# PSUM bank reassignment for the PE clock-keeping transposes and for the first expert pair's slot gather and pick transpose

A Trainium2 kernel in raw Bass, reviewed for correctness before it was run.

## The reference

~~~python
import jax, jax.numpy as jnp
from jax import lax
import numpy as np
D_MODEL = 1024
BATCH = 1
SEQ = 512
DEPTH = 1
HEAD_DIM = 64
A_Q_HEADS = 8
A_KV_HEADS = 2
A_GROUP = A_Q_HEADS // A_KV_HEADS
B_GROUPS = ((128, 1), (512, 4), (2048, 16))
B_HEADS_PER_GROUP = 4
B_HEADS = B_HEADS_PER_GROUP * len(B_GROUPS)
GRID_W = 64
ROPE_THETA = 10000.0
Q_BLOCK = 128
N_EXPERTS = 16
EXPERT_FF = 1024
EC_CAPACITY_FACTOR = 2
NORM_EPS = 1e-6
NEG_INF = -1e30
A_Q_W = A_Q_HEADS * HEAD_DIM
A_KV_W = A_KV_HEADS * HEAD_DIM
B_W = B_HEADS * HEAD_DIM
B_OUT_W = B_HEADS_PER_GROUP * HEAD_DIM
N_IN = A_Q_W + 2 * A_KV_W + 3 * B_W + 2 * D_MODEL
kernel_name = "hybrid_gqa2drope_dilated_alibi_ecmoe"
def rms_norm(x, g):
    xf = x.astype(jnp.float32)
    y = xf * lax.rsqrt(jnp.mean(xf * xf, axis=-1, keepdims=True) + NORM_EPS)
    return (y * g.astype(jnp.float32)).astype(x.dtype)
def axial_rope_tables(seq):
    rows = seq // GRID_W
    row_id = jnp.repeat(jnp.arange(rows, dtype=jnp.float32), GRID_W)
    col_id = jnp.tile(jnp.arange(GRID_W, dtype=jnp.float32), rows)
    half = HEAD_DIM // 2
    inv_freq = 1.0 / (ROPE_THETA ** (jnp.arange(0, half, 2, dtype=jnp.float32) / half))
    ang_r = row_id[:, None] * inv_freq[None, :]
    ang_c = col_id[:, None] * inv_freq[None, :]
    return (jnp.cos(ang_r)[:, None, :], jnp.sin(ang_r)[:, None, :],
            jnp.cos(ang_c)[:, None, :], jnp.sin(ang_c)[:, None, :])
def _rotate(x, cos, sin):
    n = x.shape[-1] // 2
    x1, x2 = x[..., :n], x[..., n:]
    return jnp.concatenate([x1 * cos - x2 * sin, x2 * cos + x1 * sin], axis=-1)
def apply_axial_rope(x, tables):
    cos_r, sin_r, cos_c, sin_c = tables
    xf = x.astype(jnp.float32)
    half = HEAD_DIM // 2
    out = jnp.concatenate([_rotate(xf[..., :half], cos_r, sin_r),
                           _rotate(xf[..., half:], cos_c, sin_c)], axis=-1)
    return out.astype(x.dtype)
def axial_gqa_attention(q, k, v, q_g, k_g):
    bsz, seq, _ = q.shape
    q = rms_norm(q.reshape(bsz, seq, A_Q_HEADS, HEAD_DIM), q_g)
    k = rms_norm(k.reshape(bsz, seq, A_KV_HEADS, HEAD_DIM), k_g)
    v = v.reshape(bsz, seq, A_KV_HEADS, HEAD_DIM)
    tables = axial_rope_tables(seq)
    q = apply_axial_rope(q, tables) * (HEAD_DIM ** -0.5)
    k = apply_axial_rope(k, tables)
    q = q.reshape(bsz, seq, A_KV_HEADS, A_GROUP, HEAD_DIM)
    def block(s0):
        qb = lax.dynamic_slice_in_dim(q, s0, Q_BLOCK, axis=1)
        s = jnp.einsum('bqkgd,bskd->bkgqs', qb, k).astype(jnp.float32)
        p = jax.nn.softmax(s, axis=-1).astype(v.dtype)
        return jnp.einsum('bkgqs,bskd->bqkgd', p, v)
    starts = jnp.arange(seq // Q_BLOCK, dtype=jnp.int32) * Q_BLOCK
    o = lax.map(block, starts)
    return jnp.moveaxis(o, 0, 1).reshape(bsz, seq, A_Q_W)
def dilated_window_attention(q, k, v):
    bsz, seq, _ = q.shape
    n_g = len(B_GROUPS)
    q = q.reshape(bsz, seq, n_g, B_HEADS_PER_GROUP, HEAD_DIM) * (HEAD_DIM ** -0.5)
    k = k.reshape(bsz, seq, n_g, B_HEADS_PER_GROUP, HEAD_DIM)
    v = v.reshape(bsz, seq, n_g, B_HEADS_PER_GROUP, HEAD_DIM)
    qs = [q[:, :, gi] for gi in range(n_g)]
    ks = [k[:, :, gi] for gi in range(n_g)]
    vs = [v[:, :, gi] for gi in range(n_g)]
    slopes = jnp.exp2(-8.0 * jnp.arange(1, B_HEADS + 1, dtype=jnp.float32) / B_HEADS)
    slopes = slopes.reshape(n_g, B_HEADS_PER_GROUP)
    def block(s0):
        t = s0 + jnp.arange(Q_BLOCK, dtype=jnp.int32)
        outs, lses = [], []
        for gi, (window, dil) in enumerate(B_GROUPS):
            n_side = window // (2 * dil)
            off = np.arange(-n_side, n_side + 1, dtype=np.int32) * dil
            idx = t[:, None] + jnp.asarray(off)[None, :]
            valid = (idx >= 0) & (idx < seq)
            idxc = jnp.clip(idx, 0, seq - 1)
            qb = lax.dynamic_slice_in_dim(qs[gi], s0, Q_BLOCK, axis=1)
            kg = ks[gi][:, idxc]
            vg = vs[gi][:, idxc]
            s = jnp.einsum('bqhd,bqkhd->bhqk', qb, kg).astype(jnp.float32)
            s = s - slopes[gi][:, None, None] * jnp.abs(jnp.asarray(off, jnp.float32))[None, None, :]
            s = jnp.where(valid[None, None], s, NEG_INF)
            lse = jax.nn.logsumexp(s, axis=-1)
            p = jnp.exp(s - lse[..., None]).astype(vg.dtype)
            outs.append(jnp.einsum('bhqk,bqkhd->bqhd', p, vg))
            lses.append(lse)
        w = jax.nn.softmax(jnp.stack(lses, axis=0), axis=0)
        w = jnp.swapaxes(w, 2, 3)[..., None]
        o = jnp.sum(jnp.stack(outs, axis=0).astype(jnp.float32) * w, axis=0)
        return o.astype(v.dtype)
    starts = jnp.arange(seq // Q_BLOCK, dtype=jnp.int32) * Q_BLOCK
    o = lax.map(block, starts)
    return jnp.moveaxis(o, 0, 1).reshape(bsz, seq, B_OUT_W)
def expert_choice_swiglu(h, w_router, w_gate, w_up, w_down):
    bsz, seq, dm = h.shape
    cap = EC_CAPACITY_FACTOR * seq // N_EXPERTS
    aff = jax.nn.softmax(jnp.einsum('bsd,de->bse', h, w_router).astype(jnp.float32), axis=-1)
    g, idx = lax.top_k(jnp.swapaxes(aff, 1, 2), cap)
    xin = jax.vmap(lambda hb, ib: hb[ib])(h, idx)
    a = jnp.einsum('becd,edf->becf', xin, w_gate)
    u = jnp.einsum('becd,edf->becf', xin, w_up)
    y = jnp.einsum('becf,efd->becd', jax.nn.silu(a) * u, w_down) * g[..., None].astype(h.dtype)
    return jax.vmap(lambda ib, yb: jnp.zeros((seq, dm), yb.dtype).at[ib.reshape(-1)].add(yb.reshape(-1, dm)))(idx, y)
def setup_inputs(seed: int = 0) -> dict:
    key = jax.random.key(seed)
    ks = jax.random.split(key, 16)
    f32 = jnp.float32
    nrm = lambda k, shape, fan_in: jax.random.normal(k, shape, f32) * (fan_in ** -0.5)
    gain = lambda k, shape: 1.0 + 0.02 * jax.random.normal(k, shape, f32)
    return {
        "x": jax.random.normal(ks[0], (BATCH, SEQ, D_MODEL), f32),
        "norm1_g": gain(ks[1], (DEPTH, D_MODEL)),
        "w_in": nrm(ks[2], (DEPTH, D_MODEL, N_IN), D_MODEL),
        "b_gates": 0.1 * jax.random.normal(ks[3], (DEPTH, 2 * D_MODEL), f32),
        "q_norm_g": gain(ks[4], (DEPTH, HEAD_DIM)),
        "k_norm_g": gain(ks[5], (DEPTH, HEAD_DIM)),
        "w_o_a": nrm(ks[6], (DEPTH, A_Q_W, D_MODEL), A_Q_W),
        "w_o_b": nrm(ks[7], (DEPTH, B_OUT_W, D_MODEL), B_OUT_W),
        "w_out": nrm(ks[8], (DEPTH, D_MODEL, D_MODEL), D_MODEL),
        "norm2_g": gain(ks[9], (DEPTH, D_MODEL)),
        "w_router": nrm(ks[10], (DEPTH, D_MODEL, N_EXPERTS), D_MODEL),
        "w_gate": nrm(ks[11], (DEPTH, N_EXPERTS, D_MODEL, EXPERT_FF), D_MODEL),
        "w_up": nrm(ks[12], (DEPTH, N_EXPERTS, D_MODEL, EXPERT_FF), D_MODEL),
        "w_down": nrm(ks[13], (DEPTH, N_EXPERTS, EXPERT_FF, D_MODEL), EXPERT_FF),
        "normf_g": gain(ks[14], (D_MODEL,)),
    }
def reference(x, norm1_g, w_in, b_gates, q_norm_g, k_norm_g, w_o_a, w_o_b, w_out,
              norm2_g, w_router, w_gate, w_up, w_down, normf_g):
    splits = np.cumsum([A_Q_W, A_KV_W, A_KV_W, B_W, B_W, B_W, D_MODEL])
    for l in range(DEPTH):
        h = rms_norm(x, norm1_g[l])
        z = jnp.einsum('bsd,dn->bsn', h, w_in[l])
        qa, ka, va, qb, kb, vb, ga, gb = jnp.split(z, splits, axis=-1)
        gate_a = jax.nn.sigmoid(ga + b_gates[l, :D_MODEL])
        gate_b = jax.nn.sigmoid(gb + b_gates[l, D_MODEL:])
        ya = jnp.einsum('bsc,cd->bsd', axial_gqa_attention(qa, ka, va, q_norm_g[l], k_norm_g[l]), w_o_a[l])
        yb = jnp.einsum('bsc,cd->bsd', dilated_window_attention(qb, kb, vb), w_o_b[l])
        x = x + jnp.einsum('bsc,cd->bsd', gate_a * ya + gate_b * yb, w_out[l])
        x = x + expert_choice_swiglu(rms_norm(x, norm2_g[l]), w_router[l], w_gate[l], w_up[l], w_down[l])
    return rms_norm(x, normf_g)
_drawn_inputs = setup_inputs
def setup_inputs(seed=0):
    import zlib
    import numpy as np
    out = dict(_drawn_inputs(seed))
    spreads = {}
    factors = {'norm1_g': 7.175,
     'b_gates': 7.675,
     'q_norm_g': 8.0,
     'k_norm_g': 8.0,
     'norm2_g': 3.278,
     'normf_g': 2.876}
    for name, (base, spread) in spreads.items():
        noise = np.random.default_rng([zlib.crc32(name.encode()), seed]).standard_normal(out[name].shape)
        drawn = base * np.exp(spread * noise) if base else spread * noise
        out[name] = __import__('jax').numpy.asarray(drawn.astype(out[name].dtype))
    for name, factor in factors.items():
        out[name] = (out[name] * factor).astype(out[name].dtype)
    return out
~~~

## The kernel before

This version failed with a data race:

~~~text
PsumBankConflict: PSUM bank conflict (core 0): DVE READ(psum) and the earlier PE WRITE(psum) both use PSUM bank 3, partitions 0-31, and nothing orders them: the earlier instruction is PE instruction #2418 and engine DVE is only synchronized with PE instructions through #2404. Two engines may not access one 2048-byte PSUM bank within the same 32-partition quadrant at the same time, reads included and whether or not their bytes overlap (here partitions 0-127 on PE and 0-127 on DVE): the bank is one single-ported RAM per partition and the hardware does not arbitrate. On trn2 the NEFF runs to completion and NRT reports TRAINIUM_NC_ERROR_TYPE_PSUM_COLLISION (NRT_EXEC_COMPLETED_WITH_ERR, code 1004), a colliding read can return corrupted data and a colliding Activation or DVE write is mostly dropped; measured for every pairing of a PE write, an Activation read or write and a DVE read or write in one block, clean across quadrants and across banks. Order the two with a semaphore wait, or put them on different banks. (neuron-cc's scheduler fences such pairs, in a pass concourse does not run; Tile serializes the accesses to each PSUM bank.)
Prior Instruction I-4271 :  PE Matmult out=[dt.float32@psum_set+1536:[[4096, 128], [1, 128]]] in=[dt.float32@ident_56_set:[[128, 128], [1, 128]], dt.float32@ident_56_set:[[128, 128], [1, 128]]] start_tensor_calc=True stop_tensor_calc=True is_transpose=True tile_size=(128, 128) tile_position=(0, 0) 
[cut]
~~~

Parts that the change does not touch are left out, as marked.

~~~python
import math
from contextlib import ExitStack
import numpy as np
import concourse.bass as bass
from concourse import mybir
ALU = mybir.AluOpType
ACT = mybir.ActivationFunctionType
F32 = mybir.dt.float32
F32R = mybir.dt.float32r
AX = mybir.AxisListType.X
P = 128
SEQ = 512
D = 1024
NT = SEQ // P
KC = D // P
HD = 64
A_HEADS, A_KV = 8, 2
B_GROUPS = ((128, 1), (512, 4), (2048, 16))
NG = len(B_GROUPS)
B_HPG = 4
B_HEADS = NG * B_HPG
A_Q_W, A_KV_W, B_W = A_HEADS * HD, A_KV * HD, B_HEADS * HD
NE = 16
FF = 1024
CAP = 2 * SEQ // NE
EPS = 1e-6
GRID_W = 64
ROPE_THETA = 10000.0
FAR = 1e32
HUGE = 3e38
KIB = 1024
COL_A = 0
COL_BQ = A_Q_W + 2 * A_KV_W
COL_BK = COL_BQ + B_W
COL_BV = COL_BK + B_W
COL_GA = COL_BV + B_W
COL_GB = COL_GA + D
RING = 4
SLOTS = 9
AHEAD = 11
SCALE = HD ** -0.5
SLOPES = [2.0 ** (-8.0 * (i + 1) / B_HEADS) for i in range(B_HEADS)]
# ... lines 43 to 50 left out
def encoder_block(nc, x, norm1_g, w_in, b_gates, q_norm_g, k_norm_g, w_o_a, w_o_b, w_out, norm2_g,
# ... lines 52 to 60 left out
    OA, OB = A_Q_W // P, B_HPG * HD // P
# ... lines 62 to 70 left out
    oT_lo = sb("oT_lo", [OA + OB, SEQ], 92, F32R)
    ident = sb("ident", [P], 104)
    small = sb("small", [256], 104.5)
    rope_t = sb("rope_t", [2, 2, NT, HD], 105.5)
# ... lines 75 to 114 left out
    HALF = KC // 2
# ... lines 116 to 141 left out
    with ExitStack() as ctx:
        def sem(name):
            return ctx.enter_context(nc.semaphore(name))
        psum = ctx.enter_context(nc.psum_tensor("psum", [P, 8, 512], F32))
# ... lines 146 to 150 left out
        pp = bank[0:4]
        tp = bank[4:8]
        ident_in = sem("ident_in")
        g1_in = sem("g1_in")
# ... lines 155 to 249 left out
        NA = A_HEADS * NT
        N_RES = D // P // 2 * NT
        RES0 = g_at[("res", 0, 0)]
        N_COL = 2 * NG * 2
        N_TOK = 6 * NT
# ... lines 255 to 264 left out
        HALVES = [(w, h, e) for e in range(2) for h in range(2) for w in (w_gate, w_up)]
        HALVES += [(w_down, h, e) for h in range(2) for e in range(2)]
        PAIRS = NE // 2
        def half_at(p, matrix, h, e):
            return len(HALVES) * p + HALVES.index((matrix, h, e))
        ONCE = {5: SLOTS, 7: SLOTS + 1}
# ... lines 271 to 280 left out
        A_FILL = [min(2 * NG * KC, (i + 1) * 2 * NG * KC // (NA - 1)) for i in range(NA)]
        B_FILL = [3, 6, 8, 8, 11, 14, 16, 16]
# ... lines 283 to 377 left out
        def _(pool):
            pool.memset(neg_half, -0.5).then_inc(neg_half_set, 1)
            pool.wait_ge(neg_half_set, 1)
            def power(sums, into, n, width, counted, done, first):
                pool.tensor_scalar(into, sums, 1.0 / width, EPS, ALU.mult, ALU.add).then_inc(counted, 1)
                pool.wait_ge(counted, first + 1)
                pool.tensor_tensor(into, into, neg_half[:, 0:n], ALU.pow).then_inc(done, 1)
            def rstd_of_x(c):
                pool.wait_ge(sumsq_done, c + 1)
# ... lines 387 to 403 left out
        def _(act_):
            act_.dma_start(ident[:, :], identity).then_inc(ident_in, 16)
            act_.dma_start(g1_row[:, :], norm1_g[0].partition_broadcast(P)).then_inc(g1_in, 16)
            def square_x(c):
# ... lines 408 to 457 left out
            def read_turned(c):
                for b in range(3):
                    n = 3 * c + b
                    act_.wait_ge(a_turned, n + 1)
                    src = tp[n % 4][:, :].rearrange("p (h i) -> p h i", i=P)
                    cols = slice(P * c, P * c + P)
                    if b < 2:
# ... lines 465 to 490 left out
            def read_probs(u):
# ... lines 492 to 496 left out
                last = act_.activation(pT[:, head % 2, :, cols],
                                       tp[(0, 3)[u % 2]][:, :].rearrange("p (k i) -> p k i", i=P), ACT.Copy)
                if u >= NA:
                    last = act_.activation(pT_dil[:, head % 2, :, cols],
                                           tp[1][:, 0:2 * P].rearrange("p (g i) -> p g i", i=P), ACT.Copy)
                last.then_inc(pT_done, 1)
            def read_o(i):
                act_.wait_ge(pv_done, i + 1)
                act_.activation(oT_hi[:, i, :], tp[2][:, :], ACT.Copy).then_inc(o_hi_done, 1)
            def high_col(g, hh):
                _, kind, grp, hp = col_groups[g]
# ... lines 508 to 586 left out
            def read_h2(c):
# ... lines 588 to 590 left out
                act_.activation(h2T[:, c % 2, 0:HALF, :],
                                tp[2 * (c % 2)][:, :].rearrange("p (k i) -> p k i", i=P), ACT.Copy)\
                    .then_inc(h2T_act_done, 1)
            def route_exp(c):
# ... lines 595 to 603 left out
                act_.wait_ge(slot_rstd_done, p + 1)
                cols = slice(SEQ * f, SEQ * f + SEQ)
                act_.activation(xin_of(p)[:, cols], bank[6 + f][:, :], ACT.Copy,
                                scale=slot_rstd[:, p % 2:p % 2 + 1]).then_inc(xin_read, 1)
            def copy_x2(c):
                act_.activation(x_gath[:, c, :], x2[:, c, :], ACT.Copy).then_inc(x_gath_done, 1)
            def sigmoid(i):
                wait_half_used(act_, half_at(i // 2, w_gate, 1, i % 2))
                if i >= 2:
                    act_.wait_ge(act_turned, i - 1)
                act_.activation(act[:, i % 2, :], bank[2 * (i % 2)][:, :], ACT.Sigmoid).then_inc(sig_done, 1)
            def read_act(i):
                act_.wait_ge(act_turned, i + 1)
                act_.activation(actT[:, i % 2, :, :],
                                bank[2 * (i % 2)][:, :].rearrange("p (k i) -> p k i", i=P),
                                ACT.Copy).then_inc(actT_done, 1)
            def high_y(p):
                wait_half_used(act_, half_at(p, w_down, 1, 1))
                act_.wait_ge(slot_aff_done, 2 * p + 2)
                if p:
                    act_.wait_ge(added, 8 * p)
                for f in range(2):
                    act_.activation(y_hi[:, SEQ * f:SEQ * f + SEQ], bank[4 + f][:, :], ACT.Copy,
                                    scale=slot_aff[:, p % 2:p % 2 + 1]).then_inc(y_hi_done, 1)
            read_xin(0, 0)
            read_xin(0, 1)
            for p in range(PAIRS):
                if p == PAIRS - 1:
                    act_.wait_ge(give_turned, PAIRS)
                    act_.dma_start(gf[:, :], normf_g.partition_broadcast(P)).then_inc(gf_in, 16)
                sigmoid(2 * p)
                if p == 0:
                    wait_half_used(act_, half_at(0, w_up, 0, 1))
                    for c in range(NT):
                        copy_x2(c)
                sigmoid(2 * p + 1)
                if p + 1 < PAIRS:
                    read_xin(p + 1, 0)
                read_act(2 * p)
                if p + 1 < PAIRS:
                    read_xin(p + 1, 1)
                read_act(2 * p + 1)
                high_y(p)
            for n in range(8):
                f, c = divmod(n, NT)
                cols = slice(SEQ * f, SEQ * f + SEQ)
                act_.wait_ge(added, 8 * (PAIRS - 1) + n + 1)
                act_.activation(fin[:, c, cols], x2[:, c, cols], ACT.Square,
                                accum_out=ssq_half[:, n:n + 1]).then_inc(ssq3, 1)
        @block.tensor
        def _(pe):
            def split_product(out_, k, n_k, stat, mov):
                (s_hi, s_lo), (m_hi, m_lo) = stat, mov
                pe.matmul(out_, s_hi, m_hi, start=(k == 0), stop=False)
                pe.matmul(out_, s_hi, m_lo, start=False, stop=False)
                return pe.matmul(out_, s_lo, m_hi, start=False, stop=(k == n_k - 1))
            def keep_clock(n):
                for _ in range(n):
                    pe.transpose(bank[3][:, 0:P], ident[:, :], ident[:, :])
            def turn_x(c):
                pe.wait_ge(x_normed, c + 1)
                if c >= 2:
                    pe.wait_ge(hT_lo_done, c - 1)
                for k in range(KC):
                    t = pe.transpose(turned_two[c % 2][:, k, :], x_in[:, c, P * k:P * k + P], ident[:, :])
                t.then_inc(x_turned, 1)
            def pp_take(n):
                before = [m for m in range(n) if bank_of[m] == bank_of[n]]
                if before:
                    m = before[-1]
                    if by_act[m]:
                        pe.wait_ge(proj_read_act, sum(by_act[:m + 1]))
                    else:
                        pe.wait_ge(proj_read_dve, m + 1 - sum(by_act[:m + 1]))
            def tok_group(group, n0, act_parts, parts_done=None):
                n, c = g_at[group], group[-1]
                wait_split(pe, n0)
                wait_split(pe, n0 + 1)
                pp_take(n)
                s = n0 % RING
                cols = slice(P * c, P * c + P)
                for k in range(KC):
                    if parts_done is not None:
                        pe.wait_ge(parts_done, k + 1)
                    mm = split_product(bank[bank_of[n]][:, 0:2 * P], k, KC, [t[:, k, cols] for t in act_parts],
                                       [w[:, s:s + 2, k, :] for w in (w_hi, w_lo)])
                mm.then_inc(proj_done, 1)
            def col_steps(group, n0, k0, k1):
                n = g_at[group]
                if k0 == 0:
                    wait_split(pe, n0)
                    pp_take(n)
                for k in range(k0, k1):
                    mm = split_product(bank[bank_of[n]], k, KC, [w[:, n0 % RING, k, :] for w in (w_hi, w_lo)],
                                       [t[:, k, :] for t in (hT_hi, hT_lo)])
                if k1 == KC:
                    mm.then_inc(proj_done, 1)
            def col_group(group, n0):
                col_steps(group, n0, 0, KC)
            def fill(plan, i, todo):
                for step in range(plan[i - 1] if i else 0, plan[i]):
                    col_steps(*todo[step // KC], step % KC, step % KC + 1)
            def turn_a(c):
                pe.wait_ge(a_parts, c + 1)
                for b in range(3):
                    n = 3 * c + b
                    if n >= 4:
                        pe.wait_ge(a_turned_read, n - 3)
                    for i in range(4):
                        src = q_parts[:, c % 2, 4 * b + i, :, :] if b < 2 else \
                            k_parts[:, c % 2, i // 2, i % 2:i % 2 + 2, :]
                        t = pe.transpose(tp[n % 4][:, P * i:P * i + P],
                                         src.rearrange("p a d -> p (a d)").bitcast(F32), ident[:, :])
                    t.then_inc(a_turned, 1)
            hT = (hT_hi, hT_lo)
            pe.wait_ge(ident_in, 16)
            keep_clock(20)
            turn_x(0)
            for c in range(NT):
                if c + 1 < NT:
                    turn_x(c + 1)
                pe.wait_ge(hT_lo_done, c + 1)
                tok_group(("tok", "a", 0, c), at[("a", 0)], hT)
            for kind, p in (("a", 1), ("a", 2), ("v", 0), ("v", 1)):
                for c in range(NT):
                    tok_group(("tok", kind, p, c), at[(kind, 2 * p)], hT)
            turn_a(0)
            tok_group(("tok", "v", 2, 0), at[("v", 4)], hT)
            tok_group(("tok", "v", 2, 1), at[("v", 4)], hT)
            turn_a(1)
            tok_group(("tok", "v", 2, 2), at[("v", 4)], hT)
            tok_group(("tok", "v", 2, 3), at[("v", 4)], hT)
            turn_a(2)
            turn_a(3)
            def scores_a(u):
                h, c = divmod(u, NT)
                if u >= 3:
                    pe.wait_ge(exp_done, u - 2)
                for v in range(2):
                    mm = pe.matmul(pp[u % 3][:, :], qA[:, h, P * c:P * c + P],
                                   kA[:, h // (A_HEADS // A_KV), v, :], start=(v == 0), stop=(v == 1))
                mm.then_inc(score_done, 1)
            def scores_b(u):
                head, c = divmod(u - NA, NT)
                cols = slice(P * c, P * c + P)
                if u >= NA + 2:
                    pe.wait_ge(nmax_done, u - 1)
                for g in range(NG):
                    dst = scores_two[u % 2][:, 0:SEQ] if g == 0 else \
                        scores_two[u % 2][:, SEQ + P * (g - 1):SEQ + P * g]
                    for v in range(2):
                        keys = kB[:, head % 2, g, v, :] if g == 0 else kB[:, head % 2, g, v, cols]
                        mm = pe.matmul(dst, q_of(head // 2, head % 2, g)[:, cols], keys, start=(v == 0), stop=(v == 1))
                mm.then_inc(score_done, 1)
            def turn_probs(u):
                pe.wait_ge(probs_normed, u + 1)
                if u >= NA:
                    pe.wait_ge(pT_done, u)
                    for g in range(2):
                        pe.transpose(tp[1][:, P * g:P * g + P],
                                     probs_of(u)[:, SEQ + P * g:SEQ + P * g + P], ident[:, :])
                elif u >= 2:
                    pe.wait_ge(pT_done, u - 1)
                for k in range(NT):
                    t = pe.transpose(tp[(0, 3)[u % 2]][:, P * k:P * k + P],
                                     probs_of(u)[:, P * k:P * k + P], ident[:, :])
                t.then_inc(probs_turned, 1)
            def values_a(i):
                pe.wait_ge(pT_done, 2 * NT * (i + 1))
                if i:
                    pe.wait_ge(o_lo_done, i)
                kv = 2 * i // (A_HEADS // A_KV)
                for k in range(NT):
                    for hh in range(2):
                        mm = pe.matmul(tp[2][HD * hh:HD * hh + HD, :], vA[:, k, HD * kv:HD * kv + HD],
                                       pT[:, hh, k, :], start=(k == 0), stop=(k == NT - 1))
                mm.then_inc(pv_done, 1)
            def values_b(hp):
                pe.wait_ge(pT_done, NA + 2 * NT * (hp + 1))
                pe.wait_ge(o_lo_done, OA + hp)
                for k in range(NT):
                    for hh in range(2):
                        v0 = HD * (2 * hp + hh)
                        pe.matmul(tp[2][HD * hh:HD * hh + HD, :], vB[:, k, v0:v0 + HD], pT[:, hh, k, :],
                                  start=(k == 0), stop=False, skip_group_check=True)
                for g in range(1, NG):
                    for c in range(NT):
                        for hh in range(2):
                            v0 = HD * (g * B_HPG + 2 * hp + hh)
                            cols = slice(P * c, P * c + P)
                            mm = pe.matmul(tp[2][HD * hh:HD * hh + HD, cols], vB[:, c, v0:v0 + HD],
                                           pT_dil[:, hh, g - 1, cols], start=False, stop=(g == NG - 1),
                                           skip_group_check=True)
# ... lines 797 to 839 left out
            for j in range(KC):
# ... lines 841 to 850 left out
                for b, (k0, k1) in enumerate(((0, OA), (OA, OA + OB))):
                    for k in range(k0, k1):
                        mm = split_product(tp[2 * (j % 2) + b][:, :], k - k0, k1 - k0,
                                           [w[:, n0 % RING, k, :] for w in (w_hi, w_lo)],
                                           [t[:, k, :] for t in (oT_hi, oT_lo)])
                    mm.then_inc(branch_done, 1)
            def turn_x2(c):
# ... lines 858 to 861 left out
                for k in range(KC):
                    t = pe.transpose(tp[2 * (c % 2) + k // HALF][:, P * (k % HALF):P * (k % HALF) + P],
                                     x2[:, c, P * k:P * k + P], ident[:, :])
                t.then_inc(x2_turned, 1)
            def route(c):
# ... lines 867 to 889 left out
            route(3)
            keep_clock(14)
            pe.wait_ge(aff_done, NT)
            for c in range(NT):
                t = pe.transpose(bank[0][0:NE, P * c:P * c + P], aff[:, c, :], ident[:, :])
            t.then_inc(route_turned, 1)
            keep_clock(18)
            for n in range(CAP // 8):
                pe.wait_ge(eight_taken, n + 1)
                keep_clock(12)
            keep_clock(8)
            pe.wait_ge(pos_done, 1)
            for c in range(NT):
                t = pe.transpose(bank[1][:, NE * c:NE * c + NE],
                                 count[0:NE, :].rearrange("e (i c) -> e c i", c=NT)[:, c, :], ident[0:NE, 0:NE])
            t.then_inc(route_turned, 1)
            def gather_slots(p, into):
                pe.wait_ge(pick_done, p + 1)
                for c in range(NT):
                    pe.matmul(into[:, 0:2], pick[:, c, :, :], aff[:, c, 2 * p:2 * p + 2],
                              start=(c == 0), stop=(c == NT - 1))
                for c in range(NT):
                    mm = pe.matmul(into[:, 2:3], pick[:, c, :, :], rstd[:, c:c + 1],
                                   start=(c == 0), stop=(c == NT - 1))
                mm.then_inc(slots_gathered, 1)
# ... lines 915 to 924 left out
            def turn_xin(p, f):
                pe.wait_ge(xin_read, 2 * p + f + 1)
                rows = xin_of(p)[:, SEQ * f:SEQ * f + SEQ].rearrange("p (i k) -> p k i", k=HALF)
                for k in range(HALF):
                    t = pe.transpose(bank[6 + f][:, P * k:P * k + P], rows[:, k, :], ident[:, :])
                t.then_inc(xin_turned, 1)
            def turn_pick(p, into):
                for c in range(NT):
                    t = pe.transpose(into[:, P * c:P * c + P],
                                     pick[:, c, :, :].rearrange("p a s -> p (a s)"),
                                     ident[:, :])
                t.then_inc(give_turned, 1)
            def gate_up(p, e, between=None):
# ... lines 938 to 945 left out
                    for n, w in enumerate((w_gate, w_up)):
                        m = half_at(p, w, h, e)
                        slot = slot_of(m)[0]
                        wait_half_in(pe, m)
                        for k in range(HALF):
                            for f in range(2):
                                mm = pe.matmul(bank[2 * e + n][CAP * f:CAP * f + CAP, :],
                                               xinT[:, HALF * h + k, CAP * e:CAP * e + CAP],
                                               wslot[slot][:, k, SEQ * f:SEQ * f + SEQ],
                                               start=(h == 0 and k == 0), stop=(h == 1 and k == HALF - 1))
                            if k == HALF - 1:
                                mm.then_inc(w_slot_used[slot], 1)
                            if between is not None:
                                between(2 * HALF * h + HALF * n + k)
            def turn_act(i):
                pe.wait_ge(act_done, i + 1)
                for k in range(NT):
                    part = act[:, i % 2, :].rearrange("p (i k) -> p k i", k=NT)[:, k, :]
                    t = pe.transpose(bank[2 * (i % 2)][:, P * k:P * k + P], part, ident[:, :])
                t.then_inc(act_turned, 1)
            def down(p):
                pe.wait_ge(actT_done, 2 * p + 2)
                if p:
                    pe.wait_ge(y_lo_done, 2 * p)
                else:
                    pe.wait_ge(slot_aff_done, 2)
                    pe.wait_ge(give_done, 1)
                for h in range(2):
                    halves = [half_at(p, w_down, h, e) for e in range(2)]
                    for m in halves:
                        wait_half_in(pe, m)
                    for k in range(HALF):
                        for f in range(2):
                            for e in range(2):
                                slot = slot_of(halves[e])[0]
                                mm = pe.matmul(bank[4 + f][CAP * e:CAP * e + CAP, :],
                                               actT[:, e, k, CAP * h:CAP * h + CAP],
                                               wslot[slot][:, k, SEQ * f:SEQ * f + SEQ],
                                               start=(h == 0 and k == 0), stop=(h == 1 and k == HALF - 1))
                                if k == HALF - 1 and f == 1:
                                    mm.then_inc(w_slot_used[slot], 1)
            def scatter(p, n):
                f, c = divmod(n, NT)
                if n == 0:
                    pe.wait_ge(give_done, p + 1)
                if c == 0:
                    pe.wait_ge(y_lo_done, 2 * p + f + 1)
                if n < 2 and p + 1 < PAIRS:
                    pe.wait_ge(xin_done, 2 * (p + 1) + n + 1)
                elif n >= 2 or p:
                    pe.wait_ge(added, 8 * p + n - 1)
                for part in (y_hi, y_lo):
                    mm = pe.matmul(bank[6 + n % 2][:, :], give[:, p % 2, P * c:P * c + P],
                                   part[:, SEQ * f:SEQ * f + SEQ], start=(part is y_hi), stop=(part is y_lo))
                mm.then_inc(scattered, 1)
            keep_clock(8)
            gather_slots(0, bank[4])
            gather(0, 0)
            keep_clock(5)
            turn_xin(0, 0)
            keep_clock(6)
            for p in range(PAIRS):
                def scatter_before(step):
                    if 3 <= step < 11:
                        scatter(p - 1, step - 3)
                def first_between(step):
                    if step == 3:
                        gather(0, 1)
                    if step == 5:
                        turn_xin(0, 1)
                    if step == 7:
                        turn_pick(0, bank[5])
                gate_up(p, 0, scatter_before if p else first_between)
                gate_up(p, 1)
                if p + 1 < PAIRS:
                    gather_slots(p + 1, bank[1])
                    gather(p + 1, 0)
                turn_act(2 * p)
                if p + 1 < PAIRS:
                    gather(p + 1, 1)
                    turn_xin(p + 1, 0)
                turn_act(2 * p + 1)
                if p + 1 < PAIRS:
                    turn_xin(p + 1, 1)
                    turn_pick(p + 1, bank[3])
                down(p)
            for n in range(8):
                scatter(PAIRS - 1, n)
        @block.vector
        def _(dve):
            steps = [0]
            def settle(ins):
                ins.then_inc(dve_step, 1)
                steps[0] += 1
                dve.wait_ge(dve_step, steps[0])
            dve.wait_ge(g1_in, 16)
            def norm_x(c):
                dve.wait_ge(rstd_done, c + 1)
                dve.scalar_tensor_tensor(x_in[:, c, :], x_in[:, c, :], rstd[:, c:c + 1], g1_row[:, :],
                                         ALU.mult, ALU.mult).then_inc(x_normed, 1)
            def low_hT(c):
                dve.wait_ge(hT_hi_done, c + 1)
                cols = slice(P * c, P * c + P)
                dve.tensor_tensor(hT_lo[:, :, cols], turned_two[c % 2], hT_hi[:, :, cols].bitcast(F32),
                                  ALU.subtract).then_inc(hT_lo_done, 1)
            def split_lo(n):
                dve.wait_ge(w_hi_done, n + 1)
                raw, hi, lo = parts_of(n)
                dve.tensor_tensor(lo, raw, hi.bitcast(F32), ALU.subtract).then_inc(w_split, 1)
            norm_x(0)
            split_lo(0)
            norm_x(1)
            low_hT(0)
            split_lo(1)
            norm_x(2)
            low_hT(1)
            norm_x(3)
            low_hT(2)
            low_hT(3)
            split_lo(2)
            split_lo(3)
            dve.wait_ge(rope_parts_in, 16 * 3)
            for n, g in enumerate((gq, gk)):
                dve.tensor_tensor(rope_t[:, n, 0, :, :], rope_in[:, 0, :, :],
                                  g[:, :].unsqueeze(1).to_broadcast([P, NT, HD]), ALU.mult)
                g_b = g[:, :].rearrange("p (a b i) -> p a b i", a=2, b=2)
                for b in range(2):
                    dst = rope_t[:, n, 1, :, :].rearrange("p c (a b i) -> p c a b i", a=2, b=2)[:, :, :, b, :]
# ... lines 1074 to 1077 left out
            NH = A_HEADS + A_KV
# ... lines 1079 to 1128 left out
            def low_o(i):
                dve.wait_ge(o_hi_done, i + 1)
                dve.tensor_tensor(oT_lo[:, i, :], tp[2][:, :], oT_hi[:, i, :].bitcast(F32), ALU.subtract)\
                    .then_inc(o_lo_done, 1)
            def low_col(g, hh):
# ... lines 1134 to 1192 left out
            for j in range(KC):
# ... lines 1194 to 1203 left out
                for b, m in enumerate((m_a, m_b)):
                    dve.tensor_tensor(m[:, :], stage_e[:, b, :], tp[2 * (j % 2) + b][:, :], ALU.mult)\
                        .then_inc(gates_used, 1)
                dve.wait_ge(gates_used, 2 * (j + 1))
# ... lines 1208 to 1217 left out
            def read_h2(c):
# ... lines 1219 to 1221 left out
                dve.tensor_copy(h2T[:, c % 2, HALF:KC, :],
                                tp[2 * (c % 2) + 1][:, :].rearrange("p (k i) -> p k i", i=P))\
                    .then_inc(h2T_dve_done, 1)
            def route_max(c):
# ... lines 1226 to 1267 left out
                eight = best[0:NE, 8 * r:8 * r + 8]
                settle(dve.max(eight, row))
                nxt = left[0:NE, r % 2, :]
                dve.match_replace(nxt, eight, row, -1.0).then_inc(eight_taken, 1)
                dve.wait_ge(eight_taken, r + 1)
                row = nxt
            settle(dve.tensor_scalar(taken[0:NE, :], row, 0.0, None, ALU.is_lt))
            settle(dve.tensor_tensor_scan(count[0:NE, :], taken[0:NE, :], taken[0:NE, :], 0.0, ALU.add, ALU.max))
            dve.tensor_tensor(count[0:NE, :], count[0:NE, :], taken[0:NE, :], ALU.mult).then_inc(pos_done, 1)
            dve.wait_ge(route_turned, 2)
            dve.tensor_copy(pos[:, :, :], bank[1][:, 0:NT * NE].rearrange("p (c e) -> p c e", e=NE))\
                .then_inc(pos_copied, 1)
            dve.wait_ge(pos_copied, 1)
            def make_pick(p):
                wide = [P, NT, 2, CAP]
                place = slot_id[:, :].unsqueeze(1).unsqueeze(1).to_broadcast(wide)
                own = pos[:, :, 2 * p:2 * p + 2].unsqueeze(3).to_broadcast(wide)
                if p:
                    dve.wait_ge(give_turned, p)
                dve.tensor_tensor(pick[:, :, :, :], place, own, ALU.is_equal).then_inc(pick_done, 1)
            def read_turned_xin(p, f):
                dve.wait_ge(xin_turned, 2 * p + f + 1)
                gain = g2_rows[:, HALF * f:HALF * f + HALF].unsqueeze(2).to_broadcast([P, HALF, P])
                dve.tensor_tensor(xinT[:, HALF * f:HALF * f + HALF, :],
                                  bank[6 + f][:, :].rearrange("p (k i) -> p k i", i=P), gain, ALU.mult)\
                    .then_inc(xin_done, 1)
            def read_slots(p, src):
                dve.wait_ge(slots_gathered, p + 1)
                dve.tensor_copy(slot_rstd[:, p % 2:p % 2 + 1], src[:, 2:3]).then_inc(slot_rstd_done, 1)
                for e in range(2):
                    rows = slice(CAP * e, CAP * e + CAP)
                    dve.tensor_copy(slot_aff[rows, p % 2:p % 2 + 1], src[rows, e:e + 1]).then_inc(slot_aff_done, 1)
            def read_give(p, src):
                dve.wait_ge(give_turned, p + 1)
                dve.tensor_copy(give[:, p % 2, :], src[:, :]).then_inc(give_done, 1)
            def activate(i):
                a = act[:, i % 2, :]
                dve.wait_ge(sig_done, i + 1)
                dve.tensor_tensor(a, a, bank[2 * (i % 2)][:, :], ALU.mult).then_inc(silu_half, 1)
                dve.wait_ge(silu_half, i + 1)
                wait_half_used(dve, half_at(i // 2, w_up, 1, i % 2))
                dve.tensor_tensor(a, a, bank[2 * (i % 2) + 1][:, :], ALU.mult).then_inc(act_done, 1)
            def low_y(p):
                for f in range(2):
                    dve.wait_ge(y_hi_done, 2 * p + f + 1)
                    cols = slice(SEQ * f, SEQ * f + SEQ)
                    dve.scalar_tensor_tensor(y_lo[:, cols], bank[4 + f][:, :], slot_aff[:, p % 2:p % 2 + 1],
                                             y_hi[:, cols].bitcast(F32), ALU.mult, ALU.subtract)\
                        .then_inc(y_lo_done, 1)
            def add(p):
                for n in range(8):
                    f, c = divmod(n, NT)
                    dve.wait_ge(scattered, 8 * p + n + 1)
                    part = x2[:, c, SEQ * f:SEQ * f + SEQ]
                    dve.tensor_tensor(part, part, bank[6 + n % 2][:, :], ALU.add).then_inc(added, 1)
            make_pick(0)
            read_slots(0, bank[4])
            for f in range(2):
                read_turned_xin(0, f)
            for p in range(PAIRS):
                if p:
                    add(p - 1)
                if p + 1 < PAIRS:
                    make_pick(p + 1)
                activate(2 * p)
                activate(2 * p + 1)
                if p == 0:
                    read_give(0, bank[5])
                if p + 1 < PAIRS:
                    read_slots(p + 1, bank[1])
                    for f in range(2):
                        read_turned_xin(p + 1, f)
                    read_give(p + 1, bank[3])
                low_y(p)
            add(PAIRS - 1)
            dve.wait_ge(gf_in, 16)
            for c in range(NT):
                dve.wait_ge(rstd3, c + 1)
                for f in range(2):
                    cols = slice(SEQ * f, SEQ * f + SEQ)
                    dve.scalar_tensor_tensor(fin[:, c, cols], x2[:, c, cols], rstd[:, c:c + 1], gf[:, cols],
                                             ALU.mult, ALU.mult).then_inc(fin_done, 1)
_INS = ["x", "norm1_g", "w_in", "b_gates", "q_norm_g", "k_norm_g", "w_o_a", "w_o_b", "w_out", "norm2_g",
        "w_router", "w_gate", "w_up", "w_down", "normf_g"]
def shape_constants():
    f = np.float32
    token = NT * np.arange(P)[:, None] + np.arange(NT)[None, :]
    half = HD // 2
    inv_freq = f(1.0) / (f(ROPE_THETA) ** (np.arange(0, half, 2, dtype=f) / f(half)))
    rope = np.zeros((P, 2, NT, 2, 2, HD // 4), f)
    for a, coord in enumerate((token // GRID_W, token % GRID_W)):
        angle = coord.astype(f)[..., None] * inv_freq
        rope[:, 0, :, a, :, :] = np.cos(angle)[:, :, None, :]
        rope[:, 1, :, a, 0, :] = -np.sin(angle)
        rope[:, 1, :, a, 1, :] = np.sin(angle)
    distance = np.zeros((P, NT, SEQ + 2 * P), f)
    i, j = np.arange(P)[:, None], np.arange(P)[None, :]
    for c in range(NT):
        for k in range(NT):
            far = np.abs(NT * (i - j) + c - k)
            distance[:, c, P * k:P * k + P] = -np.where(far <= B_GROUPS[0][0] // 2, far, FAR)
    for g in (1, 2):
        window, dil = B_GROUPS[g]
        far = NT * np.abs(i - j)
        share = SLOPES[g * B_HPG] / SLOPES[0]
        distance[:, :, SEQ + P * (g - 1):SEQ + P * g] = -np.where(
            (far <= window // 2) & (far % dil == 0), far * share, FAR)[:, None, :]
    slots = np.tile(np.arange(1, CAP + 1, dtype=f), (P, 1))
    return {"identity": np.eye(P, dtype=f), "rope": rope.reshape(P, 2, NT, HD), "distance": distance,
            "slots": slots}
def kernel(**inputs):
    import concourse.bacc as _bacc
    from concourse.bass_utils import run_bass_kernel_spmd as _run
    nc = _bacc.Bacc("TRN2", target_bir_lowering=False, num_devices=1)
    given = {name: np.ascontiguousarray(inputs[name]) for name in _INS} | shape_constants()
    arrays, args = {}, {}
    for name, a in given.items():
        arrays[f"in_{name}"] = a
        args[name] = nc.dram_tensor(f"in_{name}", a.shape, mybir.dt.from_np(a.dtype), kind="ExternalInput").ap()
    out = nc.dram_tensor("out", (1, SEQ, D), F32, kind="ExternalOutput").ap()
    encoder_block(nc, out=out, **args)
    r = _run(nc, [arrays], core_ids=[0])
    return r.results[0]["out"]
~~~

## The change

The dummy transposes that keep the PE clock up between routing and the expert phase should use a PSUM bank that no other engine touches at that time. `keep_clock` therefore takes a destination that defaults to `tp[1]`, and the warm-up at kernel start stays on `bank[3]`. The first pair's slot gather moves to `bank[0]` and its pick transpose to `bank[4]`, on the PE side and the DVE side alike. Bank 5 is then left to the filler until the first down projection.

~~~diff
--- before.py
+++ after.py
@@ -656,11 +656,11 @@
                 (s_hi, s_lo), (m_hi, m_lo) = stat, mov
                 pe.matmul(out_, s_hi, m_hi, start=(k == 0), stop=False)
                 pe.matmul(out_, s_hi, m_lo, start=False, stop=False)
                 return pe.matmul(out_, s_lo, m_hi, start=False, stop=(k == n_k - 1))
-            def keep_clock(n):
+            def keep_clock(n, into=tp[1]):
                 for _ in range(n):
-                    pe.transpose(bank[3][:, 0:P], ident[:, :], ident[:, :])
+                    pe.transpose(into[:, 0:P], ident[:, :], ident[:, :])
             def turn_x(c):
                 pe.wait_ge(x_normed, c + 1)
                 if c >= 2:
                     pe.wait_ge(hT_lo_done, c - 1)
@@ -716,9 +716,9 @@
                                          src.rearrange("p a d -> p (a d)").bitcast(F32), ident[:, :])
                     t.then_inc(a_turned, 1)
             hT = (hT_hi, hT_lo)
             pe.wait_ge(ident_in, 16)
-            keep_clock(20)
+            keep_clock(20, bank[3])
             turn_x(0)
             for c in range(NT):
                 if c + 1 < NT:
                     turn_x(c + 1)
@@ -998,9 +998,9 @@
                     mm = pe.matmul(bank[6 + n % 2][:, :], give[:, p % 2, P * c:P * c + P],
                                    part[:, SEQ * f:SEQ * f + SEQ], start=(part is y_hi), stop=(part is y_lo))
                 mm.then_inc(scattered, 1)
             keep_clock(8)
-            gather_slots(0, bank[4])
+            gather_slots(0, bank[0])
             gather(0, 0)
             keep_clock(5)
             turn_xin(0, 0)
             keep_clock(6)
@@ -1013,9 +1013,9 @@
                         gather(0, 1)
                     if step == 5:
                         turn_xin(0, 1)
                     if step == 7:
-                        turn_pick(0, bank[5])
+                        turn_pick(0, bank[4])
                 gate_up(p, 0, scatter_before if p else first_between)
                 gate_up(p, 1)
                 if p + 1 < PAIRS:
                     gather_slots(p + 1, bank[1])
@@ -1320,9 +1320,9 @@
                     dve.wait_ge(scattered, 8 * p + n + 1)
                     part = x2[:, c, SEQ * f:SEQ * f + SEQ]
                     dve.tensor_tensor(part, part, bank[6 + n % 2][:, :], ALU.add).then_inc(added, 1)
             make_pick(0)
-            read_slots(0, bank[4])
+            read_slots(0, bank[0])
             for f in range(2):
                 read_turned_xin(0, f)
             for p in range(PAIRS):
                 if p:
@@ -1331,9 +1331,9 @@
                     make_pick(p + 1)
                 activate(2 * p)
                 activate(2 * p + 1)
                 if p == 0:
-                    read_give(0, bank[5])
+                    read_give(0, bank[4])
                 if p + 1 < PAIRS:
                     read_slots(p + 1, bank[1])
                     for f in range(2):
                         read_turned_xin(p + 1, f)
~~~

## The check

The check is the build for the chip, then a run in the instruction-level simulator with its race detector on. The run must end, and the outputs must be finite and agree with the reference within bounds. The ways it can end:

A. it passes
B. a data race: two accesses to the same memory (SBUF, PSUM or DRAM) that nothing orders, a PSUM bank conflict among them
C. a semaphore race: a wait that different increments can meet, or an increment or clear that is not ordered with a wait and can change what the wait sees
D. deadlock or hang: instructions wait on each other for ever, whether the build finds the cycle, the simulator stops, or the run times out
E. NaN or inf turns up in an output or on the way
F. wrong values: finite, but they differ from the reference by more than the check allows
G. a read of memory that was never written or still holds another tile's data, or an access out of bounds
H. the build refuses the kernel: no space, an operand or instruction that the hardware rules do not allow, or a check of the builder such as low-precision accumulation
I. the chip stops the program with an error

## The review, before the run

**What failed before.** The reported write at `psum_set+1536` is bank 3. PE #2404 to #2418 is exactly 14 instructions, which matches `keep_clock(14)` after `route(3)`. The DVE read was therefore very likely the router logits of token block 3, still in bank 3. The filler now goes to `tp[1]`, which is bank 5 because `tp = bank[4:8]`.

**Bank 5, filler after `route(3)`.**
- The last reader on another engine is DVE in `read_h2(2)`, through `tp[2 * (c % 2) + 1]`; c = 3 uses bank 7.
- That read fills half of `h2T` and increments `h2T_dve_done`. `route(2)` consumes `h2T` on PE, so PE must have waited for it. The wait is in the omitted lines, but the data dependency demands it.
- Later fillers (18, 8 × 12, 8, 8, 5, 6) meet no reader of bank 5. DVE's selection works from bank 0 and SBUF, `pos` comes from bank 1, and `read_xin` reads banks 6 and 7.
- The next real writer is `down(0)` on PE itself. `high_y(0)` reads bank 5 only after the `w_down` halves are used. No live data is overwritten.

**Bank 3 at start.** `keep_clock(20, bank[3])` precedes all other PSUM traffic. Later writers of that bank are on PE.

**Bank 0, `gather_slots(0, bank[0])`.**
- Earlier readers: DVE's selection reads the transposed affinities. PE waits for `pick_done` ≥ 1, and `make_pick(0)` follows the whole selection on DVE. The logits that may have used bank 0 are covered by `wait_ge(aff_done, NT)`.
- Readers: `read_slots(0, bank[0])` waits for `slots_gathered` ≥ 1, then makes one `slot_rstd` copy and two `slot_aff` copies.
- Next writer: `gate_up(0, 0)`, whose first matmul targets bank 0. The chain through `xin_read` covers only the `slot_rstd` copy, because ACT waits on `slot_rstd_done` alone.
- The `slot_aff` copies are covered by `xin_done`. `gate_up` reads `xinT`, so it needs `xin_done` ≥ 1, and DVE issues `read_turned_xin(0, 0)` after all three copies. The earlier error message counts synchronisation as "through #n" per engine, so this order is enough.
- The gather's two accumulation groups (columns 0:2, then 2:3) run one after the other. The second start clears bits and leaves data, as the Trainium skill's PSUM page states. Later pairs use the same pattern in bank 1.

**Bank 4, `turn_pick(0, bank[4])`.**
- The earlier ACT read of `tp[0]` in `read_h2(2)` is ordered by `h2T_act_done`, which routing also needs.
- `read_give(0, bank[4])` waits for `give_turned` ≥ 1. `down(0)` rewrites bank 4 only after `pe.wait_ge(give_done, 1)`.
- Producer and consumer were both changed, for the slots and for the pick transpose.

**Counts and progress.** No semaphore changed.
- `slot_aff_done` reaches 2 and `give_done` reaches 1 before `down(0)`.
- `make_pick(1)` waits for `give_turned` ≥ 1, issued at step 7 of `gate_up(0, 0)`.
- `read_turned_xin(0, 1)` needs the `turn_xin(0, 1)` of step 5. No cycle arises.

**Operands.** `into[:, 0:P]` is a 128 × 128 fp32 transpose within one bank. The default argument `tp[1]` exists when `keep_clock` is defined. Values are unaffected.

**Least trusted place.** `gather_slots(p + 1, bank[1])` visibly waits only for `pick_done`. DVE issues `make_pick(p + 1)` before `activate(2 * p)`, and that activation reads bank 1. The ordering must come from a wait in the omitted head of `gate_up(p, 1)`. This code is not part of the change, but the failing run stopped before reaching it.

A second doubt is a default-argument `keep_clock` call in omitted lines while bank 5 is in use, for instance between `turn_x2` and `route`. The old filler bank was equally busy with projections and scores in those phases, so such a call is unlikely.

Chances: A 0.70, B 0.19, C 0.01, D 0.02, E 0.01, F 0.04, G 0.01, H 0.01, I 0.01.

Forecast: A

## The result

The version failed with a data race.

~~~text
PsumBankConflict: PSUM bank conflict (core 0): PE WRITE(psum) and the earlier DVE READ(psum) both use PSUM bank 1, partitions 0-31, and nothing orders them: the earlier instruction is DVE instruction #431 and engine PE is only synchronized with DVE instructions through #429. Two engines may not access one 2048-byte PSUM bank within the same 32-partition quadrant at the same time, reads included and whether or not their bytes overlap (here partitions 0-127 on DVE and 0-127 on PE): the bank is one single-ported RAM per partition and the hardware does not arbitrate. On trn2 the NEFF runs to completion and NRT reports TRAINIUM_NC_ERROR_TYPE_PSUM_COLLISION (NRT_EXEC_COMPLETED_WITH_ERR, code 1004), a colliding read can return corrupted data and a colliding Activation or DVE write is mostly dropped; measured for every pairing of a PE write, an Activation read or write and a DVE read or write in one block, clean across quadrants and across banks. Order the two with a semaphore wait, or put them on different banks. (neuron-cc's scheduler fences such pairs, in a pass concourse does not run; Tile serializes the accesses to each PSUM bank.)
Prior Instruction I-6759 : DVE TensorTensor wait:S[w_slot_used3]>=1 out=[dt.float32@act_120_set:[[1024, 128], [1, 512]]] in=[dt.float32@act_120_set:[[1024, 128], [1, 512]], dt.float32@psum_set+512:[[4096, 128], [1, 512]]] op=AluOpType.mult  update:S[act_done]++1
Current Instruction I-4539 :  PE Matmult wait:S[pick_done]>=2 out=[dt.float32@psum_set+512:[[4096, 128], [1, 2]]] in=[dt.float32@aff_92_set+2:[[64, 128], [1, 2]], dt.float32@pick_119_set:[[512, 128], [1, 128]]] start_tensor_calc=True stop_tensor_calc=False tile_size=(128, 128) tile_position=(0, 0) 
~~~

## The repair

A later version passed the same check. Against the failing version:

~~~diff
--- before.py
+++ after.py
@@ -899,18 +899,20 @@
                 keep_clock(12)
             keep_clock(8)
             pe.wait_ge(pos_done, 1)
             for c in range(NT):
                 t = pe.transpose(bank[1][:, NE * c:NE * c + NE],
                                  count[0:NE, :].rearrange("e (i c) -> e c i", c=NT)[:, c, :], ident[0:NE, 0:NE])
             t.then_inc(route_turned, 1)
             def gather_slots(p, into):
                 pe.wait_ge(pick_done, p + 1)
+                if p:
+                    pe.wait_ge(act_done, 2 * p - 1)
                 for c in range(NT):
                     pe.matmul(into[:, 0:2], pick[:, c, :, :], aff[:, c, 2 * p:2 * p + 2],
                               start=(c == 0), stop=(c == NT - 1))
                 for c in range(NT):
                     mm = pe.matmul(into[:, 2:3], pick[:, c, :, :], rstd[:, c:c + 1],
                                    start=(c == 0), stop=(c == NT - 1))
                 mm.then_inc(slots_gathered, 1)
             def gather(p, f):
                 if p >= 2:
~~~

## Why

**The lines.** In the pair loop PE runs `gate_up(p, 0, ...)`, `gate_up(p, 1)`, then `gather_slots(p + 1, bank[1])`, and only after that `turn_act(2 * p)`. In this version the whole guard of `gather_slots` is `pe.wait_ge(pick_done, p + 1)`.

On DVE, `make_pick(p + 1)` comes before `activate(2 * p)`. The second multiply of `activate` reads `bank[2 * (i % 2) + 1]`, which is bank 1 for every even `i`. `pick_done` is therefore raised before the bank 1 read is issued, and it says nothing about that read.

**How the message arises.** The current instruction waits for `S[pick_done]>=2`, writes `psum_set+512` and reads `aff_92_set+2`. With 512 fp32 per bank, `+512` is bank 1. The threshold 2 and the offset 2 both give slot pair 1, so this is `gather_slots(p + 1, bank[1])` on trip p = 0.

The prior instruction multiplies into offset 0 of `act` from `psum_set+512` and raises `act_done`. On that trip this is the last line of `activate(0)`; `activate(1)` would read bank 3.

DVE traces `make_pick(1)`, the multiply by bank 0, then the multiply by bank 1. If those are #429, #430 and #431, then "only synchronized with DVE instructions through #429" is exactly what `pick_done` ≥ 2 proves. The numbering is an inference; the operands and semaphores in the message are not.

The first printed PE wait that covers the read is `pe.wait_ge(act_done, i + 1)` in `turn_act(2 * p)`, which stands after the gather. The message shows that no earlier wait, printed or left out, supplied the order. In the printed lines the same gap recurs on every trip with `p + 1 < PAIRS`, seven in all; the message reports the first.

**Relation to the change.** These lines are the same in the earlier version, whose run ended at the bank 3 conflict. The change cleared that conflict and let the run come this far. The fault is old and newly reached, not introduced by the new banks.

**The repair.** It adds

`if p:` / `pe.wait_ge(act_done, 2 * p - 1)`

inside `gather_slots`, where `p` is the pair being gathered. The call for pair p + 1 waits for `act_done` ≥ 2p + 1. `activate(2 * p)` makes increment 2p + 1, and the increment is attached to the bank 1 multiply itself. So the read has finished before the gather writes, on all seven trips. `if p:` exempts `gather_slots(0, bank[0])`, which runs before any activation.

This cures the fault rather than silencing the check. It should add no deadlock, and the passing run shows none: the PE work that `activate(2 * p)` visibly needs precedes the gather, namely `gate_up(p, 0)` with the previous pair's scatters, the earlier `turn_pick`, and the previous pair's `turn_act` and `down`. `turn_act(2 * p)` asks for the same count shortly afterwards, so the wait is only moved earlier.

The two added lines are the whole difference between the failing and the passing version. The bank changes reviewed above stay as they were and pass.

**Not settled.** How far apart the two accesses would be in real time is not shown. Issuing the gather after `turn_act(2 * p)` should also order them; not run.

## On a chip

Yes, it can do harm if DVE runs late: nothing in hardware holds the gather back, and it overwrites columns 0 to 2 of the up projection that `activate(2 * p)` still has to read in full, besides colliding in the bank. The Trainium skill's PSUM page says such a collision ends in status 1004 and can corrupt the read. Whether the timing would bring it about is not shown, since the 32 matmuls of `gate_up(p, 1)` stand between and may give DVE time.

## The review in hindsight

The review found the place and then explained it away. It wrote that `gather_slots(p + 1, bank[1])` "visibly waits only for `pick_done`" and that DVE issues `make_pick(p + 1)` before the activation that reads bank 1. That is the fault.

The wrong step is: "The ordering must come from a wait in the omitted head of `gate_up(p, 1)`." A wait was assumed because the code needed one. No printed line could prove it absent, but the printed lines spoke against it. `gate_up(p, 1)` writes `bank[2 * e + n]` with e = 1, which is banks 2 and 3, so it has no need of its own to wait for a bank 1 read made on the same trip. The first printed PE wait on `act_done` is in `turn_act(2 * p)`, after the gather.

The review also set the place aside as "not part of the change", while noting that the earlier run had never reached it. That note should have raised the chance of B above 0.19.

Its checks of banks 0, 3, 4 and 5 held: the passing version keeps those assignments.

## What to carry to other kernels

When a run stops at its first conflict, everything after that point is untested, so review the later phases as new code even where the change leaves them alone. For each PSUM write that reuses a bank, find, for each other engine that uses the bank, a draining barrier that holds both engines, or a wait that covers its last access there: on a semaphore raised by that access or by a later compute instruction or drain of that engine, directly or through a chain of waits; a semaphore raised by an earlier instruction of the same engine does not cover that access. If the only wait that would order the two stands after the write in program order, or has to be supposed, count the pair as unordered.
